# A change to a kernel

A Trainium2 kernel in raw Bass. Each change is traced through the code before it is run; then its result is given, and at the end why.

## The inputs

From the reference program:

~~~python
D_MODEL = 1024
BATCH = 1
SEQ = 256
DEPTH = 2
N_HEADS = 8
N_KV_HEADS = 2
HEAD_DIM = 64
Q_PER_KV = N_HEADS // N_KV_HEADS
ATTN_WIDTH = N_HEADS * HEAD_DIM
KV_WIDTH = N_KV_HEADS * HEAD_DIM
N_BRANCH = 3
CMP_LEN = 32
CMP_STRIDE = 16
CMP_HIDDEN = 128
SEL_LEN = 64
SEL_TOPK = 16
N_LOCAL_SEL = 2
WINDOW = 512
Q_BLOCK = 64
CONV_WIDTH = D_MODEL // 2
CONV_KERNEL = 31
MIX_WIDTH = ATTN_WIDTH + CONV_WIDTH
IN_WIDTH = ATTN_WIDTH + 6 * KV_WIDTH + N_HEADS * N_BRANCH + 2 * CONV_WIDTH
ROPE_THETA = 500000.0
ROPE_DIM = HEAD_DIM // 4
D_FF = 7 * D_MODEL // 2
N_EXPERTS = 8
TOP_K = 2
MOE_BLOCK = 128
EPS = 1e-6
GRID_W = 64
CTX_LEN = 256
N_MIXERS = 4
ROPE_THETA_2 = 10000.0
NEG_INF = -1e30
Q_BLOCK_2 = 128
D_FF_2 = -(-(8 * D_MODEL) // (3 * 256)) * 256
SWA_HEADS = D_MODEL // HEAD_DIM
SWA_KV_HEADS = 4
SWA_WINDOW = 128
NA_HEADS = D_MODEL // HEAD_DIM
NA_KH = 8
NA_KW = 16
NA_QCB = 16
NA_SLAB = 2 * NA_KW
POOL_WINDOWS = (2, 4, 8, 16)
POOL_GROUPS = len(POOL_WINDOWS)
def setup_inputs(seed=0):
    out = dict(first_inputs(seed))
    for name, value in second_inputs(seed + 1).items():
        if name != "x":
            out[name + "_2"] = value
    return out
def setup_inputs(seed=0):
    import zlib
    import numpy as np
    out = dict(_drawn_inputs(seed))
    spreads = {}
    factors = {'q_norm_g': 5.591,
     'k_norm_g': 4.055,
     'cmp_pos_k': 7.355,
     'conv_ln_b': 3.106,
     'b_ada_2': 6.117,
     'g_mix_2': 8.0,
     'g_ffn_2': 3.683,
     'swa_g_q_2': 8.0,
     'swa_g_k_2': 8.0,
     'swa_sink_2': 8.0,
     'na_g_q_2': 8.0,
     'na_g_k_2': 8.0,
     'na_rpb_2': 8.0}
    for name, (base, spread) in spreads.items():
        noise = np.random.default_rng([zlib.crc32(name.encode()), seed]).standard_normal(out[name].shape)
        drawn = base * np.exp(spread * noise) if base else spread * noise
        out[name] = jnp.asarray(drawn.astype(out[name].dtype))
    for name, factor in factors.items():
        out[name] = (out[name] * factor).astype(out[name].dtype)
    return out
~~~

## The kernel

This version passes the check below. Parts that the changes do not touch are left out, as marked.

~~~python
import math
from contextlib import ExitStack
import numpy as np
import concourse.bass as bass
from concourse import mybir
F32 = mybir.dt.float32
I32 = mybir.dt.int32
U32 = mybir.dt.uint32
ALU = mybir.AluOpType
ACT = mybir.ActivationFunctionType
AX = mybir.AxisListType
P = 128
S = 256
QT = S // P
D = 1024
KC = D // P
HD = 64
EPS = 1e-6
NEG = -1e30
TINY = float(np.finfo(np.float32).tiny)
# ... lines 21 to 27 stand in the diff
COLW = 256
SLOTS = 6
# ... lines 30 to 32 left out
HALVES = ((0, 512), (2048, 384))
MOE_SLOTS = 10
# ... lines 35 to 42 stand in the diff
       "x0 x1 nc x2 q0 x3 x4 q1 c4 x5 c5 x6 kx0 c6 kc0 x7 c7 x8 kx1 c8 kc1 x9 c9 x10 c10 c11 x11".split())
QKV_TILES = ((4, 0, 1, 2, 3, 5), tuple(range(12)))
# ... lines 45 to 88 left out
def free(a, dims, off=0):
    return bass.AP(tensor=a.tensor, offset=a.offset + off, ap=[list(a.ap[0])] + dims)
# ... lines 91 to 98 left out
        self.bias = more.get("bias", False)
# ... lines 100 to 115 left out
def first_batches():
    out = []
    for qt in range(QT):
        for a in (0, 2):
            heads = both_sides(a)
            sides = [64 * (j % 2) for j in range(4)]
            for br, nk in ((0, NCMP), (1, P * (qt + 1)), (2, P * (qt + 1))):
                out.append(Batch(qt, heads, [pair_heads(h) for h in heads], [(0, c) for c in sides], nk,
                                 "cmp" if br == 0 else ("slc", "win")[br - 1], (br, sides),
                                 "cmp" if br == 0 else "causal", (a // 2, a // 2 + 2), gate=br))
    return out
# ... lines 127 to 145 left out
def scalar_banks():
    out, n = [], 0
    def vector(count):
        nonlocal n
        n += count
    def scalar(count=1):
        nonlocal n
        for _ in range(count):
            out.append(n % 2)
            n += 1
    def attend(batches, conv=False):
        if batches[0].gate is None:
            out.append(n % 2)
            return
        for i, b in enumerate(batches):
            for t_ in range(b.nkc):
                scalar() if t_ % 2 else vector(1)
            if conv and i in CONV_SUMS:
                vector(1)
# ... lines 165 to 172 stand in the diff
        for item in QKV[i]:
            if item[0] in "xc":
# ... lines 175 to 181 left out
def build(nc, a, out):
    ctx = ExitStack()
    with ctx:
        def sb(name, shape, dt=F32):
            return ctx.enter_context(nc.sbuf_tensor(name, shape, dt))
        def sem(name):
            return ctx.enter_context(nc.semaphore(name))
# ... lines 189 to 199 left out
        gates_sigmoid = sem("gates_sigmoid")
# ... lines 201 to 203 left out
        conv_diagonal = sem("conv_diagonal")
        conv_multiplied = sem("conv_multiplied")
        conv_taken = sem("conv_taken")
# ... lines 207 to 209 left out
        kcm_ready = sem("kcm_ready")
# ... lines 211 to 220 left out
        probT_ready = sem("probT_ready")
# ... lines 222 to 234 left out
        qT_ready = sem("qT_ready")
        qk_ready = sem("qk_ready")
# ... lines 237 to 248 left out
        root_in = sem("root_in")
# ... lines 250 to 279 left out
        root_out = sem("root_out")
# ... lines 281 to 322 left out
        big = sb("big", [P, QT * 3072])
        bigc = sb("bigc", [P, QT * 2048])
        work = sb("work", [P, QT * D])
        prob = sb("prob", [P, 2 * 4 * 512])
# ... lines 327 to 329 left out
        kT = sb("kT", [P, 8 * 2 * S])
        biasb = sb("biasb", [P, 2 * 4 * S])
# ... lines 332 to 341 left out
        colA = sb("colA", [P, 104])
# ... lines 343 to 346 left out
        gain1 = sb("gain1", [P, 2 * 4 * HD])
# ... lines 348 to 350 left out
        w2 = sb("w2", [P, 2 * 2 * HD])
# ... lines 352 to 355 left out
        cos1 = sb("cos1", [P, 24])
        sin1 = sb("sin1", [P, 24])
        rpb = biasb[0:16, 0:NDR * SKW]
        small = sb("small", [P, 256])
        hid = sb("hid", [P, 2 * 60])
        kcm = work[0:16, 1536:1792]
        kcT = sb("kcT", [P, 16])
# ... lines 363 to 373 left out
        pacc = ctx.enter_context(nc.psum_tensor("pacc", [P, 2048], F32))
        pt = [ctx.enter_context(nc.psum_tensor(f"pt{i}", [P, 512], F32)) for i in range(2)]
        po = ctx.enter_context(nc.psum_tensor("po", [P, 512], F32))
# ... lines 377 to 389 left out
        hTv = hT[:, :].rearrange("p (k t) -> p k t", k=KC)
        hTcv = hTc.rearrange("p (k t) -> p k t", k=KC)
        wv = work[:, :].rearrange("p (t n) -> p t n", t=QT)
        qTv = qT[:, :].rearrange("p (c t) -> p c t", c=8)
# ... lines 394 to 419 left out
        DOWN_PARTS = 6
# ... lines 421 to 427 left out
        qkz = big[:, 0:QT * 12 * HD].rearrange("p (t h d) -> p t h d", t=QT, h=12)
        sqv = work[:, 0:QT * 12 * HD].rearrange("p (t h d) -> p t h d", t=QT, h=12)
        val1 = big[:, 1536:2048].rearrange("p (t n) -> p t n", t=QT)
        ug = big[:, 2048:4096].rearrange("p (c t) -> p c t", c=8)
        padded = big[:, 4096:4096 + CC * (S + TAPS - 1)].rearrange("p (c t) -> p c t", c=CC)
        kvp = bigc[:, 0:1024].rearrange("p (w v t) -> p w v t", w=2, v=2)
        blk = bigc[:, 1024:1984].rearrange("p (w i v n) -> p w i v n", w=2, i=16, v=2)
        y = bigc[:, 1984:3008].rearrange("p (c t) -> p c t", c=CC)
        y2 = bigc[:, 3008:4032].rearrange("p (c t) -> p c t", c=CC)
        mixed = big[:, 3072:5120].rearrange("p (k t) -> p k t", k=KC)
# ... lines 438 to 445 stand in the diff
        w_in = [W["w_in"][i] for i in range(2)]
        w_out = [W["w_out"][i] for i in range(2)]
# ... lines 448 to 454 left out
        def ada_tile(w, n):
            group, part = divmod(n, KC // 2)
            return w[256 * part:256 * part + 256, D * group:D * group + D].rearrange("(a p) n -> p a n", p=P), ("row", D)
        stream = []
        for l in range(2):
            mods = iter(range(24))
# ... lines 461 to 467 stand in the diff
                    stream.append(("tile", w.rearrange("(i p) h -> p i h", p=P), ("cmp", P)))
                else:
                    stream.append(("tile",) + col_tile(w_in[l], *IN_TILE[item]))
            for n in mods:
# ... lines 472 to 484 left out
        for item in stream:
# ... lines 486 to 515 left out
        COL = {}
# ... lines 517 to 546 left out
            def due(name, k=1):
                seen[name] = seen.get(name, 0) + k
                return seen[name]
            return due
        def attention_view(b, which):
            c, base = b.k[which]
            hi = base + HD
# ... lines 554 to 561 left out
        def value_view(b, which, kc, layer1):
            br, cols = b.v
# ... lines 564 to 688 left out
        def _(pe):
# ... lines 690 to 698 left out
            def bank():
                n = pos["t"]
                pos["t"] += 1
                return pt[n % 2], bank_filled[n % 2], n // 2 + 1, bank_emptied[n % 2]
            ada_at = [0]
            def ada_tiles(count):
                for _ in range(count):
                    group, part = divmod(ada_at[0], KC // 2)
# ... lines 707 to 733 left out
            def transpose(dst, src, n=P):
                return pe.transpose(dst, src, ident[0:n, 0:n])
# ... lines 736 to 749 left out
            def token_tile(w, n, src, ready=None, into=None):
# ... lines 751 to 753 left out
                for q in range(QT):
                    if ready is not None:
                        ready(q)
                    for k in range(KC):
                        ins = pe.matmul(t[:, q * 256:q * 256 + n], src[:, k, q * P:q * P + P], w[:, k, 0:n],
                                        start=(k == 0), stop=(k == KC - 1))
                        if k == 0:
                            behind(ins)
# ... lines 762 to 767 left out
            def behind(ins):
                if owed[0]:
# ... lines 770 to 776 stand in the diff
                for b in batches:
                    exps.append(exps[-1] + 4 + b.sink)
                pos["taken"], pos["exps"] = taken0 + len(batches), exps[-1]
                order = [None]
                def turn_into(s):
# ... lines 782 to 784 left out
                    if s >= 3:
                        pe.wait_ge(turn_free[b], pos.get(("turned", b), 0))
                    elif b:
# ... lines 788 to 805 left out
                def turn(i):
# ... lines 807 to 809 left out
                    for t_ in range(b.nkc):
# ... lines 811 to 816 left out
                        for n, (j, kc) in enumerate(blocks):
                            if b.gate is None and kc == 0:
                                pe.wait_ge(exp_done, exps[i] + j + 1)
# ... lines 820 to 825 left out
                def output(i):
# ... lines 827 to 848 left out
                    if b.gate is None:
                        pe.wait_ge(roots_ready, due("roots_ready"))
                        for j in b.sides():
                            half, col = b.out_at(j)
                            share = den[:, 24 + (i % 4) * 4 + j:25 + (i % 4) * 4 + j]
                            ins = pe.matmul(po[half:half + HD, S + col:S + col + P], free(share, [[0, HD]]), ident,
                                            start=True, stop=True, skip_group_check=True)
# ... lines 856 to 858 left out
                if beside is not None:
                    beside()
                scores(1)
# ... lines 862 to 867 stand in the diff
                    turn(i)
                    if i + lead + 1 <= last:
                        scores(i + lead + 1)
                    if i < mods:
                        ada_tiles(1)
                    if conv is not None:
                        conv(i)
# ... lines 875 to 878 left out
            def project_out(src, res, conv=False, beside=None):
# ... lines 880 to 902 left out
            def ffn(src, groups, fresh):
# ... lines 904 to 912 left out
                def first_group():
                    tiles = [slot_view(n0 + j, ("col", COLW)) for j in range(2)]
                    for q in range(QT):
                        turned_half(fresh, q)
                        for cc in range(2):
                            lo = (q ^ cc) * P
# ... lines 919 to 926 left out
                            if q == 1:
                                ins.then_inc(gate_up_done[cc], 1)
                def gate_up(i):
# ... lines 930 to 933 left out
                    if i == 3:
                        for cc in range(2):
                            pe.wait_ge(act_ready[cc], f + 1)
# ... lines 937 to 955 left out
                def down(g):
# ... lines 957 to 970 left out
                    for m in order:
# ... lines 972 to 977 left out
                        ins = pe.matmul(down_bank[m][:, 0:512], left[m], right[m], start=(g == 0), stop=(g == groups - 1),
                                        skip_group_check=True)
# ... lines 980 to 1086 left out
            def moe_dense():
# ... lines 1088 to 1119 left out
                with pe.Fori(0, NE) as e:
# ... lines 1121 to 1128 left out
                    for h in range(2):
                        for t in range(7):
                            arrived(e, ("d", h, t, 0))
                            for i in range(4):
                                for q in range(QT):
                                    o = (2 * q + h) * 512
                                    pe.matmul(pacc[:, o:o + 512], wide(4 * t + i)[:, q * P:q * P + P],
                                              moe_view(("d", h, t, 0))[:, i, :], start=False, stop=True,
                                              skip_group_check=True)
# ... lines 1138 to 1173 left out
            def turn_heads(src, width, first, nheads, part=None):
                for q in range(QT):
                    for c4 in range(0, nheads // 2, 4) if part is None else (4 * part,):
# ... lines 1177 to 1182 left out
                        for k in range(m):
                            cc = c4 + k
# ... lines 1185 to 1206 left out
            def behind_experts():
                for i in range(2):
# ... lines 1209 to 1221 left out
                    for item in QKV[i][:-1]:
# ... lines 1223 to 1232 left out
                        elif i == 0:
                            pe.wait_ge(heads_ready, {"kc": 1, "kx": 5, "q0": 7, "q1": 9}[item])
# ... lines 1235 to 1238 left out
                        else:
                            pe.wait_ge(heads_ready, 10 + {"q0": 2, "q1": 4, "kx0": 7, "kc0": 8, "kx1": 11, "kc1": 12}[item])
# ... lines 1241 to 1246 left out
                    pe.wait_ge(qT_ready, due("qT_ready"))
                    attention(swa_batches(False) if i == 0 else na_batches(), layer1=(i == 1),
                              beside=lambda: project(QKV[i][-1]))
# ... lines 1250 to 1252 left out
                    mixer_end(i, 0, hTv, xv)
                    if i == 0:
                        pe.wait_ge(qT_ready, due("qT_ready"))
                        attention(swa_batches(True), behind_sums=True)
# ... lines 1257 to 1263 stand in the diff
                        continue
                    if item == "cols":
# ... lines 1266 to 1279 stand in the diff
                            pe.wait_ge(blocks_ready, due("blocks_ready"))
                        which = int(item[3])
# ... lines 1282 to 1284 left out
                        for i in range(16):
                            ins = pe.matmul(t[0:30, 0:P], blk[:, which, i, :, :], w[:, i, :], start=(i == 0), stop=(i == 15))
                            if i == 0:
                                behind(ins)
# ... lines 1289 to 1343 left out
                    else:
                        t, filled, uses, emptied = bank()
                        pe.wait_ge(emptied, uses)
                        for q in range(QT) if fresh is not None else [None]:
                            lo, hi = (0, S) if q is None else (q * P, q * P + P)
# ... lines 1349 to 1359 left out
                def conv_sums(i):
                    if i not in CONV_SUMS:
                        return
                    if i == CONV_SUMS[0]:
# ... lines 1364 to 1367 left out
                    pe.wait_ge(emptied, uses)
                    for cc in range(CC):
# ... lines 1370 to 1397 stand in the diff
                project_out(hTv, xv, conv=True)
                if l == 1:
                    for i in range(SLOTS + 1):
                        pe.sem_inc(slot_free[i], 1)
                if l == 0:
                    ffn(hTv, FF1 // COLW, xv)
# ... lines 1404 to 1437 left out
        def _(act):
# ... lines 1439 to 1450 left out
            def root(v):
                act.wait_ge(root_in, due("root_in"))
                act.activation(v, v, ACT.Sqrt).then_inc(root_out, 1)
            mods = [0]
            def mod_rows(count):
                for _ in range(count):
                    n, part = divmod(mods[0], KC // 2)
                    mods[0] += 1
                    if part == KC // 2 - 1:
# ... lines 1460 to 1464 left out
            def head_squares():
                n = stats[0]
                stats[0] += 1
                act.wait_ge(heads_filled, n + 1)
# ... lines 1469 to 1475 stand in the diff
                    b = batches[i]
                    act.wait_ge(odd_filled, due("odd_filled"))
                    if b.gate is None:
# ... lines 1479 to 1488 left out
                def exp(i, j):
# ... lines 1490 to 1493 left out
                    act.activation(prob[:, o:o + b.nk], prob[:, o:o + b.nk], ACT.Exp, scale=-1.0,
                                   bias=den[:, 8 + (i % 4) * 4 + j:9 + (i % 4) * 4 + j],
# ... lines 1496 to 1499 left out
                def copy_shares(i):
                    act.wait_ge(output_done, due("output_done"))
                    if batches[i].gate is None:
                        act.activation(chunks[:, 0:S], po[:, S:2 * S], ACT.Copy).then_inc(shares_copied, 1)
                for j in range(4):
                    exp(0, j)
                for j in range(4):
                    exp(1, j)
                lead = batches[0].ahead
                for i, b in enumerate(batches):
                    if i and batches[i - 1].gate is None:
                        copy_shares(i - 1)
# ... lines 1512 to 1518 left out
                    if b.nkc > 1:
# ... lines 1520 to 1526 stand in the diff
                    copy_shares(last)
                else:
                    due("output_done", sum(b.gate == 2 for b in batches))
            group0 = [0]
            def ffn(groups):
# ... lines 1532 to 1534 left out
                for cc in range(2):
                    act.wait_ge(gate_up_done[cc], f + 1)
                    act.activation(silu[:, cc * S:cc * S + S], pt[cc][:, 0:S], ACT.Silu).then_inc(silu_ready[cc], 1)
# ... lines 1538 to 1549 left out
            def experts():
                X = pacc[:, 0:512]
                gate_bank = [pacc[:, 512 * i:512 * i + 512] for i in range(3)] * 2
                def expert(e, between=None):
# ... lines 1554 to 1563 left out
                    for h in range(2):
                        act.wait_ge(y_done, e * 2 + (h + 1))
                        act.wait_ge(y_free, e * 2 + (h + 1))
                        act.activation(ysum[0:CAP, h, :], (X, pt[0])[h][0:CAP, :], ACT.Copy).then_inc(y_copied, 1)
# ... lines 1568 to 1587 left out
            for l in range(2):
                lead = FRONT[l].index("u0")
                mod_rows(FRONT[l][:lead].count("ada"))
                if l:
# ... lines 1592 to 1616 stand in the diff
                        act.wait_ge(vector_setup, ANGLES_IN)
                        act.activation(ang[:, 24:72], ang[:, 24:72], ACT.Sin).then_inc(sines, 1)
                    elif item == "u3":
                        act.wait_ge(u_ready, due("u_ready"))
                        act.activation(ug[:, 4:8, :], ug[:, 4:8, :], ACT.Sigmoid).then_inc(conv_gate, 1)
                    elif item[0] in "qs":
# ... lines 1623 to 1625 left out
                        if item[0] == "q":
                            act.activation(sqv[:, :, j:j + 7:2, :], src, ACT.Square).then_inc(qk_squared, 1)
                        else:
# ... lines 1629 to 1643 stand in the diff
                    ins = act.activation(hTv[:, CC + cc, :], y[:, cc, :], ACT.Silu,
                                         scale=colA[:, COL["conv_ln_g"] + CC * l + cc:COL["conv_ln_g"] + CC * l + cc + 1],
                                         bias=colA[:, COL["conv_ln_b"] + CC * l + cc:COL["conv_ln_b"] + CC * l + cc + 1])
# ... lines 1647 to 1672 left out
        def _(ve):
# ... lines 1674 to 1677 left out
            def link(ins):
                chain[0] += 1
                ins.then_inc(vector_chain, 1)
                ve.wait_ge(vector_chain, chain[0])
            def go(ins):
                chain[0] += 1
                ins.then_inc(vector_chain, 1)
            def settle():
                ve.wait_ge(vector_chain, chain[0])
            def tell(name, k=1):
                settle()
                ve.sem_inc(name, k)
            def bank():
                n = pos["t"]
                pos["t"] += 1
                fills[n % 2] += 1
                return pt[n % 2], bank_filled[n % 2], fills[n % 2], bank_emptied[n % 2]
# ... lines 1695 to 1699 left out
            def root():
                tell(root_in)
                ve.wait_ge(root_out, due("root_out"))
# ... lines 1703 to 1739 left out
            def head_norm(z, n, gains, at, sq):
                link(ve.tensor_tensor(sq, z, z, ALU.mult))
                r = small[0:z.shape[0], at:at + n]
                link(ve.tensor_reduce(r, sq, AX.X, ALU.add))
                link(ve.tensor_scalar(r, r, 1.0 / HD, EPS, ALU.mult, ALU.add))
                link(ve.reciprocal(r, r))
# ... lines 1746 to 1751 stand in the diff
                for n in reversed(shape):
                    dims.insert(0, [k, n])
                    k *= n
                t = [free(ropet[0:np_, 256 * j:256 * j + 1], dims) for j in range(4)]
                go(ve.tensor_tensor(t[0], x1, cos, ALU.mult))
                go(ve.tensor_tensor(t[1], x2, sin, ALU.mult))
                go(ve.tensor_tensor(t[2], x2, cos, ALU.mult))
                go(ve.tensor_tensor(t[3], x1, sin, ALU.mult))
                settle()
# ... lines 1761 to 1767 stand in the diff
                    ve.wait_ge(scores_done, due("scores_done"))
                    if b.bias:
# ... lines 1770 to 1772 left out
                    for j in range(4):
# ... lines 1774 to 1777 left out
                        def scaled(lo, hi, other, start):
                            into, out_of = prob[:, o + lo:o + hi], pacc[:, raw + lo:raw + hi]
                            if len(other.shape) == 3:
                                into, out_of = [v.rearrange("p (a k) -> p a k", a=2) for v in (into, out_of)]
# ... lines 1782 to 1844 left out
                def result(b):
# ... lines 1846 to 1854 left out
                    tell(output_taken)
                shift(0)
                if beside is not None:
                    beside()
                shift(1)
                gated = batches[0].gate is not None
                if not gated:
# ... lines 1862 to 1868 stand in the diff
                        shift(i + lead)
                    take_even(i, 0)
                    if i and batches[i - 1].gate in (None, 2):
                        result(batches[i - 1])
# ... lines 1873 to 1877 left out
                    elif i < last:
# ... lines 1879 to 1884 left out
            def ffn(src, groups):
# ... lines 1886 to 1948 left out
                for cc in range(2):
                    ve.wait_ge(silu_ready[cc], f + 1)
# ... lines 1951 to 1961 left out
            def ffn_sum(dst, gates=None, apart=None):
                f = group0[0] - 1
                n0, _, _, _, groups = ffn_plan[f]
                part = DOWN_PARTS * f
                first, u2, u4, u3 = [probT[:, 512 * j:512 * j + 512] for j in range(4)]
                def add(q):
                    total = apart[q] if apart else wv[:, 0, :]
                    low, high = total[:, 0:512], total[:, 512:1024]
                    if q == 0:
                        ve.wait_ge(down_copied, f + 1)
                        ve.wait_ge(down_part, part + 2)
                        go(ve.tensor_tensor(low, first, down_bank[2][:, 0:512], ALU.add))
                        ve.wait_ge(down_part, part + 3)
                        link(ve.tensor_tensor(u2, first, down_bank[6], ALU.add))
                        ve.sem_inc(down_freed, 1)
                        ve.wait_ge(down_part, part + 4)
                        link(ve.tensor_tensor(u4, u2, down_bank[5], ALU.add))
                        ve.wait_ge(down_part, part + 5)
                        link(ve.tensor_tensor(high, u4, down_bank[3], ALU.add))
                    else:
                        ve.wait_ge(down_part, part + 6)
# ... lines 1983 to 2028 left out
            def moe_sparse():
# ... lines 2030 to 2076 left out
                def expert(e, last=False):
# ... lines 2078 to 2090 left out
                    if not last:
                        ve.tensor_copy(hcur, big[:, bass.ds((e + 1) * EW, EW)]).then_inc(h_current, 1)
# ... lines 2093 to 2250 left out
            for l in range(2):
# ... lines 2252 to 2257 left out
                def taps(count):
                    for k in range(tap_at[0], min(TAPS, tap_at[0] + count)):
                        for cc in [c for c in range(CC) if c != TENSOR_CHANNEL]:
                            wk = convv[:, cc, l * TAPS + k:l * TAPS + k + 1]
                            src = padded[:, cc, k:k + S]
                            if k == 0:
                                o = COL["conv_b"] + CC * l + cc
                                go(ve.tensor_scalar(y[:, cc, :], src, wk, colA[:, o:o + 1], ALU.mult, ALU.add))
                            else:
                                go(ve.scalar_tensor_tensor(out=y[:, cc, :], in0=src, scalar=wk, in1=y[:, cc, :],
                                                           op0=ALU.mult, op1=ALU.add))
                        settle()
                    tap_at[0] += count
# ... lines 2271 to 2284 left out
                def take_front(item):
# ... lines 2286 to 2306 left out
                    elif item == "w2":
                        go(ve.tensor_copy(kcm[0:NCMP, :], t[0:NCMP, 0:256]))
                    elif item[0] == "c":
                        go(ve.tensor_copy(turned_in[0:30, P * j:P * j + P], t[0:30, 0:P]))
                    elif item == "ht":
                        go(ve.tensor_copy(hid[:, 0:60], t[:, 0:60]))
                    elif item == "g":
                        go(ve.tensor_copy(turned_in[0:24, :], t[0:24, 0:S]))
# ... lines 2315 to 2326 stand in the diff
                        make_angles()
                        continue
                    if item == "kv":
                        take_keys_values()
                        ve.wait_ge(conv_gate, due("conv_gate"))
                        link(ve.tensor_tensor(padded[:, :, TAPS - 1:], ug[:, 0:4, :], ug[:, 4:8, :], ALU.mult))
# ... lines 2333 to 2335 left out
                    if item == "u3" and l == 0:
                        angles_ready()
                    if item == "u3":
# ... lines 2339 to 2389 stand in the diff
                        if i == 3:
                            ve.wait_ge(conv_taken, l + 1)
                            ve.sem_inc(conv_ready, 1)
                    elif i == CONV_SUMS[0]:
                        t, filled, uses, emptied = bank()
                        ve.wait_ge(filled, uses)
                        link(ve.scalar_tensor_tensor(out=y, in0=free(t[:, 0:1], [[0, CC], [1, S]]), scalar=-1.0 / CW,
# ... lines 2397 to 2399 left out
                    elif i == CONV_SUMS[1]:
                        t, filled, uses, emptied = bank()
                        ve.wait_ge(filled, uses)
                        link(ve.tensor_scalar(y2[:, 0, :], t[:, 0:S], 1.0 / CW, EPS, ALU.mult, ALU.add))
                        ve.sem_inc(emptied, 1)
# ... lines 2405 to 2411 stand in the diff
                if l == 1:
                    ve.wait_ge(ada_done, 1)
# ... lines 2414 to 2418 left out
                norm(gains("ffn_norm_g", l), None, hTv, add_sum(xv, 1), early=True)
                if l == 0:
                    ffn(hTv, FF1 // COLW)
# ... lines 2422 to 2628 left out
~~~

## The check

Each version is built for the chip and then run in the instruction-level simulator with its race detector on. The run must end, and the outputs must be finite and agree with the reference within bounds. A version can fail by a data race, a semaphore race, a deadlock, NaN or inf, wrong values, a read of memory that it has not written, or a refusal by the build. The simulator fills memory that was never written with NaN and refuses most reads of bytes that still belong to an earlier tile.

## Change 1, to the kernel above

~~~diff
--- before.py
+++ after.py
@@ -21,7 +21,9 @@
 NCMP = 15
 TAPS = 31
 TENSOR_CHANNEL = 3
-DIAGONALS = 8
+DIAGONALS = 16
+TAPS_AT_ONCE = 8
+EARLY_HEADS = 10
 CW = 512
 CC = CW // P
 AW = 512
@@ -35,8 +37,8 @@
 MODS_EARLY = 12
 STRIPS = 4
 CONV_SUMS = (5, 9)
-FRONT = ("u0 ada u1 ada cols u2 ada ada u3 ada ada kv ada q0 ada q1 ada cmp0 s0 ada cmp1 cv cv ada ht s1 w2 cv g cv ada gt".split(),
-         "u0 ada u1 ada u2 ada u3 ada kv ada ada q0 ada ada q1 ada cmp0 s0 ada cmp1 cv cv ada ht s1 w2 cv g cv ada gt".split())
+FRONT = ("u0 ada u1 ada cols u2 ada ada u3 ada ada kv ada q0 ada q1 ada cmp0 s0 ada cmp1 cv cv ada ht g s1 w2 hq ada gt hk hc".split(),
+         "u0 ada u1 ada u2 ada u3 ada kv ada ada q0 ada ada q1 ada cmp0 s0 ada cmp1 cv cv ada ht g s1 w2 hq ada gt hk hc".split())
 IN_TILE = {"q0": (0, 256), "q1": (256, 256), "kv": (512, 256), "s0": (768, 256), "s1": (1024, 256), "g": (1280, 24),
            "u0": (1304, 256), "u1": (1560, 256), "u2": (1816, 256), "u3": (2072, 256)}
 QKV = ("c4 c0 c1 nx c2 x4 x0 kc x1 kx x2 q0 x3 c3 c5 q1 x5".split(),
@@ -165,8 +167,7 @@
     vector(1)
     for l in range(2):
         for item in FRONT[l]:
-            scalar() if item[0] in "qs" else vector({"kv": 2, "cols": 3, "ada": 0, "cv": 0}.get(item, 1))
-        vector(3 + 1)
+            scalar() if item[0] in "qs" else vector({"kv": 2, "cols": 3, "ada": 0, "cv": 0, "hq": 2}.get(item, 1))
         attend(first_batches(), conv=True)
     vector(2 + 20)
     for i in range(2):
@@ -438,8 +439,9 @@
         spread = [pacc[:, 1024:1536], pacc[:, 1536:2048], po[:, :], pada[:, :]]
         choice = work[:, 1024:1056].rearrange("p (t c e) -> p t c e", t=QT, c=2)
         turned_in = prob[0:32, 0:2 * P]
-        diagonals = prob[:, 2048 - DIAGONALS * P:2048].rearrange("p (s n) -> p s n", s=DIAGONALS)
+        diagonals = biasb[:, 0:DIAGONALS * P].rearrange("p (s n) -> p s n", s=DIAGONALS)
         glog = small[:, 0:QT * 24].rearrange("p (t n) -> p t n", t=QT)
+        head_roots = small[:, 64:88].rearrange("p (t h) -> p t h", t=QT)
         w2v = w2[:, :].rearrange("p (l w d) -> p l w d", l=2, w=2)
         convv = convw[:, :].rearrange("p (c n) -> p c n", c=CC)
         W = {n: a[n] for n in a}
@@ -461,7 +463,7 @@
             for item in FRONT[l]:
                 if item == "ada":
                     stream.append(("tile",) + ada_tile(w_ada[l], next(mods)))
-                elif item in ("w2", "cols", "ht", "gt", "cv"):
+                elif item in ("w2", "cols", "ht", "gt", "cv", "hq", "hk", "hc"):
                     continue
                 elif item in ("cmp0", "cmp1"):
                     w = W[("cmp_w1_k", "cmp_w1_v")[int(item[3])]][l]
@@ -770,7 +772,7 @@
                     ins.then_inc(tile_used, owed[0])
                     owed[0] = 0
                 return ins
-            def attention(batches, layer1=False, mods=0, beside=None, conv=None, behind_sums=False):
+            def attention(batches, layer1=False, mods=0, beside=None, conv=None, behind_sums=False, meanwhile=None):
                 last = len(batches) - 1
                 taken0 = pos.get("taken", 0)
                 exps = [pos.get("exps", 0)]
@@ -862,6 +864,8 @@
                 lead = batches[0].ahead
                 if lead == 2:
                     scores(2)
+                if meanwhile is not None:
+                    meanwhile()
                 for i in range(last + 1):
                     if i:
                         output(i - 1)
@@ -1257,7 +1261,17 @@
                         mixer_end(0, 1, mixed, xcv, beside=turn_ahead)
             for l in range(2):
                 fresh = xv
-                taps_at = 0
+                taps_at = [0]
+                def multiply_taps():
+                    for k in range(taps_at[0], min(TAPS, taps_at[0] + TAPS_AT_ONCE)):
+                        pe.wait_ge(conv_diagonal, l * TAPS + k + 1)
+                        ins = pe.matmul(po[:, S:2 * S], diagonals[:, k % DIAGONALS, :], padded[:, TENSOR_CHANNEL, k:k + S],
+                                        start=(k == 0), stop=(k == TAPS - 1), skip_group_check=True)
+                        ins.then_inc(conv_multiplied, 1)
+                    taps_at[0] += TAPS_AT_ONCE
+                def rest_of_taps():
+                    multiply_taps()
+                    multiply_taps()
                 for item in FRONT[l]:
                     if item == "ada":
                         ada_tiles(1)
@@ -1266,14 +1280,35 @@
                         turn_columns()
                         continue
                     if item == "cv":
-                        if taps_at == 0:
+                        if taps_at[0] == 0:
                             pe.wait_ge(conv_padded, l + 1)
-                        for k in range(taps_at, min(TAPS, taps_at + DIAGONALS)):
-                            pe.wait_ge(conv_diagonal, l * TAPS + k + 1)
-                            ins = pe.matmul(po[:, 0:S], diagonals[:, k % DIAGONALS, :], padded[:, TENSOR_CHANNEL, k:k + S],
-                                            start=(k == 0), stop=(k == TAPS - 1))
-                            ins.then_inc(conv_multiplied, 1)
-                        taps_at += DIAGONALS
+                        multiply_taps()
+                        continue
+                    if item == "hq":
+                        pe.wait_ge(qk_ready, due("qk_ready"))
+                        for q in range(QT):
+                            t, filled, uses, emptied = bank()
+                            pe.wait_ge(emptied, uses)
+                            for cc in range(4):
+                                ins = transpose(t[:, cc * P:cc * P + P], qkz[:, q, 2 * cc:2 * cc + 2, :])
+                                if cc == 0:
+                                    behind(ins)
+                            ins.then_inc(filled, 1)
+                        continue
+                    if item == "hk":
+                        pe.wait_ge(qk_ready, due("qk_ready"))
+                        t, filled, uses, emptied = bank()
+                        pe.wait_ge(emptied, uses)
+                        for br in range(2):
+                            for q in range(QT):
+                                ins = transpose(t[:, br * S + q * P:br * S + q * P + P], qkz[:, q, 8 + 2 * br:10 + 2 * br, :])
+                        ins.then_inc(filled, 1)
+                        continue
+                    if item == "hc":
+                        pe.wait_ge(kcm_ready, due("kcm_ready"))
+                        t, filled, uses, emptied = bank()
+                        pe.wait_ge(emptied, uses)
+                        transpose(t[:, 0:NCMP], kcm[0:NCMP, 0:P], NCMP).then_inc(filled, 1)
                         continue
                     if item in ("cmp0", "cmp1"):
                         if item == "cmp0":
@@ -1370,28 +1405,8 @@
                         ins = pe.matmul(t[:, 0:S], cst("ones"), (y if i == CONV_SUMS[0] else y2)[:, cc, :],
                                         start=(cc == 0), stop=(cc == CC - 1))
                     ins.then_inc(filled, 1)
-                pe.wait_ge(qk_ready, due("qk_ready"))
-                for q in range(QT):
-                    t, filled, uses, emptied = bank()
-                    pe.wait_ge(emptied, uses)
-                    for cc in range(4):
-                        ins = transpose(t[:, cc * P:cc * P + P], qkz[:, q, 2 * cc:2 * cc + 2, :])
-                        if cc == 0:
-                            behind(ins)
-                    ins.then_inc(filled, 1)
-                t, filled, uses, emptied = bank()
-                pe.wait_ge(emptied, uses)
-                for br in range(2):
-                    for q in range(QT):
-                        ins = transpose(t[:, br * S + q * P:br * S + q * P + P], qkz[:, q, 8 + 2 * br:10 + 2 * br, :])
-                ins.then_inc(filled, 1)
-                pe.wait_ge(kcm_ready, due("kcm_ready"))
-                t, filled, uses, emptied = bank()
-                pe.wait_ge(emptied, uses)
-                transpose(t[:, 0:NCMP], kcm[0:NCMP, 0:P], NCMP).then_inc(filled, 1)
                 pe.wait_ge(qT_ready, due("qT_ready"))
-                pe.wait_ge(conv_taken, l + 1)
-                attention(first_batches(), mods=24 - MODS_EARLY, conv=conv_sums)
+                attention(first_batches(), mods=24 - MODS_EARLY, conv=conv_sums, meanwhile=rest_of_taps)
                 if l == 1:
                     turn_mod(48 // (KC // 2) - 1).then_inc(ada_done, 1)
                 pe.wait_ge(mixed_attn, due("mixed_attn"))
@@ -1469,7 +1484,7 @@
                 o = (n % 2) * 512
                 act.activation(work[:, o:o + 512], pt[passing_bank()][:, :], ACT.Square).then_inc(heads_squared, 1)
                 root(small[:, 8 * n:8 * n + 8])
-            def exps(batches, mods_beside=0, conv=False):
+            def exps(batches, mods_beside=0, conv=None):
                 last = len(batches) - 1
                 order = turn_order(passing_bank()) if batches[0].gate is None else None
                 def take_odd(i, t_):
@@ -1520,7 +1535,12 @@
                         act.sem_inc(probT_odd, 1)
                     if i < mods_beside:
                         mod_rows(1)
-                    if conv and i == CONV_SUMS[0] + 2:
+                    if conv is not None and i == 1:
+                        o = COL["conv_b"] + CC * conv + TENSOR_CHANNEL
+                        act.wait_ge(conv_multiplied, (conv + 1) * TAPS)
+                        act.activation(y[:, TENSOR_CHANNEL, :], po[:, S:2 * S], ACT.Identity, bias=colA[:, o:o + 1])\
+                           .then_inc(conv_taken, 1)
+                    if conv is not None and i == CONV_SUMS[0] + 2:
                         act.wait_ge(conv_stage, due("conv_stage"))
                         act.activation(y2, y, ACT.Square).then_inc(conv_squared, 1)
                 if batches[last].gate is None:
@@ -1592,25 +1612,21 @@
                     norm_stats(xv)
                 taps_at = [0]
                 def make_diagonals():
-                    for k in range(taps_at[0], min(TAPS, taps_at[0] + DIAGONALS)):
+                    for k in range(taps_at[0], min(TAPS, taps_at[0] + TAPS_AT_ONCE)):
                         used = l * TAPS + k + 1 - DIAGONALS
                         if used > 0:
                             act.wait_ge(conv_multiplied, used)
                         act.activation(diagonals[:, k % DIAGONALS, :], ident, ACT.Copy,
                                        scale=convv[:, TENSOR_CHANNEL, l * TAPS + k:l * TAPS + k + 1]).then_inc(conv_diagonal, 1)
-                    taps_at[0] += DIAGONALS
+                    taps_at[0] += TAPS_AT_ONCE
                 for item in FRONT[l][lead:]:
                     if item == "kv":
                         if l == 0:
                             act.wait_ge(vector_setup, COLUMNS_IN)
                         make_diagonals()
-                    elif item == "cv" and taps_at[0] < TAPS:
                         make_diagonals()
                     elif item == "cv":
-                        o = COL["conv_b"] + CC * l + TENSOR_CHANNEL
-                        act.wait_ge(conv_multiplied, (l + 1) * TAPS)
-                        act.activation(y[:, TENSOR_CHANNEL, :], po[:, 0:S], ACT.Identity, bias=colA[:, o:o + 1])\
-                           .then_inc(conv_taken, 1)
+                        make_diagonals()
                     elif item == "ada":
                         mod_rows(1)
                     elif item == "u2" and l == 0:
@@ -1629,15 +1645,16 @@
                             act.activation(sqv[:, :, 8 + 2 * j:10 + 2 * j, :], src[:, :, 0:2, :], ACT.Square)\
                                .then_inc(qk_squared, 1)
                         if item == "s1":
-                            root(small[:, 64:88])
+                            root(head_roots[:, :, EARLY_HEADS:12])
                     elif item == "w2":
                         root(small[0:NCMP, 96:98])
                     elif item == "ht":
                         act.wait_ge(hidden_raw, due("hidden_raw"))
                         act.activation(hid[:, 60:120], hid[:, 0:60], ACT.Gelu_apprx_tanh).then_inc(hidden_ready, 1)
+                        root(head_roots[:, :, 0:EARLY_HEADS])
                 act.wait_ge(gate_logits, due("gate_logits"))
                 act.activation(glog, glog, ACT.Sigmoid).then_inc(gates_sigmoid, 1)
-                exps(first_batches(), 24 - MODS_EARLY, conv=True)
+                exps(first_batches(), 24 - MODS_EARLY, conv=l)
                 root(y2[:, 0, :])
                 act.wait_ge(conv_stage, due("conv_stage"))
                 for cc in range(CC):
@@ -1746,6 +1763,20 @@
             def head_scale(z, n, at):
                 r = small[0:z.shape[0], at:at + n]
                 link(ve.tensor_tensor(z, z, free(r, [[1, n], [0, HD]]), ALU.mult))
+            def head_statistics(lo, hi):
+                r = head_roots[:, :, lo:hi]
+                link(ve.tensor_reduce(r, sqv[:, :, lo:hi, :], AX.X, ALU.add))
+                link(ve.tensor_scalar(r, r, 1.0 / HD, EPS, ALU.mult, ALU.add))
+                link(ve.reciprocal(r, r))
+                tell(root_in)
+            def finish_head_part(lo, hi):
+                ve.wait_ge(root_out, due("root_out"))
+                n = hi - lo
+                part = qkz[:, :, lo:hi, :]
+                link(ve.tensor_tensor(part, part, free(head_roots[:, :, lo:hi], [[12, QT], [1, n], [0, HD]]), ALU.mult))
+                rotate(part[:, :, :, 0:8], part[:, :, :, 8:16], free(cos1[:, 0:1], [[8, QT], [0, n], [1, 8]]),
+                       free(sin1[:, 0:1], [[8, QT], [0, n], [1, 8]]), (QT, n, 8))
+                ve.sem_inc(qk_ready, 1)
             def rotate(x1, x2, cos, sin, shape):
                 np_ = x1.shape[0]
                 dims, k = [], 1
@@ -1761,7 +1792,7 @@
                 go(ve.tensor_tensor(x1, t[0], t[1], ALU.subtract))
                 go(ve.tensor_tensor(x2, t[2], t[3], ALU.add))
                 settle()
-            def attention(batches, beside=None, into=hTv, conv=None):
+            def attention(batches, beside=None, into=hTv, conv=None, around_shares=None):
                 last = len(batches) - 1
                 def shift(i):
                     b = batches[i]
@@ -1862,7 +1893,9 @@
                     bank_log.append(pos["t"] % 2)
                     order = turn_order(pos["t"] % 2)
                 if gated:
+                    around_shares(0)
                     shares(0)
+                    around_shares(1)
                 lead = batches[0].ahead
                 for i, b in enumerate(batches):
                     if 1 < i + lead <= last:
@@ -2315,12 +2348,31 @@
                     else:
                         go(ve.tensor_copy(glog, t[:, 0:48].rearrange("p (t n) -> p t n", t=QT)))
                     tell(emptied)
-                z = big[:, 0:QT * 12 * HD].rearrange("p (h d) -> p h d", d=HD)
-                sq = work[:, 0:QT * 12 * HD].rearrange("p (h d) -> p h d", d=HD)
                 kz = kcm[0:NCMP, 0:128].rearrange("p (h d) -> p h d", d=HD)
-                TAPS_AFTER = {"kv": 4, "q0": 5, "q1": 5, "cmp0": 3, "s0": 4, "ht": 3}
+                TAPS_AFTER = {"kv": 4, "q0": 5, "q1": 5, "cmp0": 3, "s0": 4, "cmp1": 2, "ht": 3}
                 for item in FRONT[l][lead:]:
                     if item in ("ada", "cv"):
+                        continue
+                    if item == "hq":
+                        for q in range(QT):
+                            t, filled, uses, emptied = bank()
+                            ve.wait_ge(filled, uses)
+                            go(ve.tensor_copy(qTv[:, 0:4, q * P:q * P + P], t[:, :].rearrange("p (c t) -> p c t", c=4)))
+                            tell(emptied)
+                        finish_head_part(EARLY_HEADS, 12)
+                        continue
+                    if item == "hk":
+                        t, filled, uses, emptied = bank()
+                        ve.wait_ge(filled, uses)
+                        go(ve.tensor_copy(kT[:, 0:512], t[:, :]))
+                        tell(emptied)
+                        continue
+                    if item == "hc":
+                        t, filled, uses, emptied = bank()
+                        ve.wait_ge(filled, uses)
+                        go(ve.tensor_copy(kcT[:, 0:NCMP], t[:, 0:NCMP]))
+                        tell(emptied)
+                        ve.sem_inc(qT_ready, 1)
                         continue
                     if item == "cols":
                         take_columns()
@@ -2339,51 +2391,33 @@
                         tell(u_ready)
                     elif item == "cmp1":
                         tell(hidden_rows)
+                        head_statistics(0, EARLY_HEADS)
                     elif item == "ht":
                         tell(hidden_raw)
                     elif item == "s1":
-                        r = small[:, 64:88]
-                        link(ve.tensor_reduce(r, sq, AX.X, ALU.add))
-                        link(ve.tensor_scalar(r, r, 1.0 / HD, EPS, ALU.mult, ALU.add))
-                        link(ve.reciprocal(r, r))
-                        tell(root_in)
+                        head_statistics(EARLY_HEADS, 12)
                     elif item == "w2":
                         head_norm(kz, 2, None, 96, work[0:NCMP, 1792:1920].rearrange("p (h d) -> p h d", d=HD))
                         tell(root_in)
                     elif item == "g":
                         tell(gate_rows_in)
-                        ve.wait_ge(root_out, due("root_out"))
-                        head_scale(z, 24, 64)
-                        for q in range(QT):
-                            rotate(qkz[:, q, :, 0:8], qkz[:, q, :, 8:16], free(cos1[:, 8 * q:8 * q + 1], [[0, 12], [1, 8]]),
-                                   free(sin1[:, 8 * q:8 * q + 1], [[0, 12], [1, 8]]), (12, 8))
-                        ve.sem_inc(qk_ready, 1)
-                        def take_queries(q):
-                            t, filled, uses, emptied = bank()
-                            ve.wait_ge(filled, uses)
-                            go(ve.tensor_copy(qTv[:, 0:4, q * P:q * P + P], t[:, :].rearrange("p (c t) -> p c t", c=4)))
-                            tell(emptied)
                     elif item == "gt":
                         tell(gate_logits)
+                        ve.wait_ge(root_out, due("root_out"))
+                        head_scale(kz, 2, 96)
+                        link(ve.tensor_tensor(kz, kz, free(gain1[0:NCMP, 256 * l + 192:256 * l + 193], [[0, 2], [1, HD]]),
+                                              ALU.mult))
+                        rotate(kz[:, :, 0:8], kz[:, :, 8:16], free(cos1[0:NCMP, 16:17], [[0, 2], [1, 8]]),
+                               free(sin1[0:NCMP, 16:17], [[0, 2], [1, 8]]), (2, 8))
+                        ve.sem_inc(kcm_ready, 1)
                     taps(TAPS_AFTER.get(item, 0))
-                ve.wait_ge(root_out, due("root_out"))
-                head_scale(kz, 2, 96)
-                link(ve.tensor_tensor(kz, kz, free(gain1[0:NCMP, 256 * l + 192:256 * l + 193], [[0, 2], [1, HD]]), ALU.mult))
-                rotate(kz[:, :, 0:8], kz[:, :, 8:16], free(cos1[0:NCMP, 16:17], [[0, 2], [1, 8]]),
-                       free(sin1[0:NCMP, 16:17], [[0, 2], [1, 8]]), (2, 8))
-                ve.sem_inc(kcm_ready, 1)
-                take_queries(0)
-                take_queries(1)
-                t, filled, uses, emptied = bank()
-                ve.wait_ge(filled, uses)
-                go(ve.tensor_copy(kT[:, 0:512], t[:, :]))
-                tell(emptied)
-                t, filled, uses, emptied = bank()
-                ve.wait_ge(filled, uses)
-                go(ve.tensor_copy(kcT[:, 0:NCMP], t[:, 0:NCMP]))
-                tell(emptied)
-                ve.wait_ge(gates_sigmoid, due("gates_sigmoid"))
-                ve.sem_inc(qT_ready, 1)
+                    if item == "ht":
+                        finish_head_part(0, EARLY_HEADS)
+                def gates_and_taps(part):
+                    if part == 0:
+                        ve.wait_ge(gates_sigmoid, due("gates_sigmoid"))
+                    else:
+                        taps(3)
                 def conv_beside(i):
                     if i < 4:
                         taps(2)
@@ -2405,7 +2439,7 @@
                     elif i == CONV_SUMS[1] + 1:
                         link(ve.reciprocal(y2[:, 0, :], y2[:, 0, :]))
                         ve.sem_inc(root_in, 1)
-                attention(first_batches(), conv=conv_beside)
+                attention(first_batches(), conv=conv_beside, around_shares=gates_and_taps)
                 ve.wait_ge(root_out, due("root_out"))
                 link(ve.tensor_tensor(y, y, free(y2[:, 0, 0:1], [[0, CC], [1, S]]), ALU.mult))
                 ve.sem_inc(conv_stage, 1)
~~~

### Trace

1. Hunks in order.
   - Constants: `DIAGONALS` 8→16, plus new `TAPS_AT_ONCE=8` and `EARLY_HEADS=10`.
   - `FRONT`: `g` moves before `s1`, two `cv` are dropped, `hq hk hc` are added.
   - `scalar_banks`: `hq` counts 2, and `vector(3 + 1)` goes.
   - `diagonals` moves from `prob` to `biasb`; `head_roots` names `small[:, 64:88]`.
   - The stream skips the new items.
   - PE attention gains `meanwhile`. Taps move from `po[:, 0:S]` to `po[:, S:2S]`, half of them inside attention. Query/key transposes move into FRONT, and `pe.wait_ge(conv_taken, l + 1)` is removed.
   - ACT: the `po` evacuation moves into `exps` at `i == 1`; head roots split in two.
   - VE: statistics and rotation split 10 + 2; `gates_sigmoid` wait and taps move to `around_shares`.

2. Bank count. Old tail: two query banks, one key, one `kc`, so 4. New: `hq` 2, `hk` 1, `hc` 1. `"hq"[0]` is `h`, so it is not taken for a scalar item. PE and VE both call `bank()` twice, once and once in the same FRONT order. The parity list agrees.

3. Diagonal space. 16·128 = 2048 columns; `biasb` is `2 * 4 * S` = 2048. It fits exactly. `rpb` aliases `biasb[0:16, ...]`; where `rpb` is filled is left out, so that overlap cannot be decided here.

4. Diagonal ring. ACT at `kv` makes k = 0..15, first `cv` 16..23, second `cv` 24..30. PE multiplies 0..7 and 8..15 at its two `cv`, then 16..23 and 24..30 in `rest_of_taps`. For l=0, k=16, ACT waits `conv_multiplied` ≥ 1; k=23 waits 8; k=30 waits 15. PE reaches 16 inside FRONT without needing k ≥ 16, so no cycle. For l=1, k=0, the wait is 31+1-16 = 16, long met; k=15 waits 31. Reuse is ordered, at l=1 by ACT's `exps` wait for all 31 taps of layer 0.

5. Head pieces. ACT squares: `q0`/`q1` give heads 0..7, `s0` gives 8, 9, `s1` gives 10, 11. `head_statistics(0, 10)` at `cmp1` follows `s0` in FRONT, and `(10, 12)` is at `s1`. Where VE waits for `qk_squared` is left out. The `[[12, QT], [1, n], [0, HD]]` view steps 12 per token tile, matching `head_roots`' t-stride. Rotation needs 2·10·8 = 160 elements of a 256-element scratch piece. `cos1` reaches 8+7 = 15 of 24. Shapes hold.

6. Could the roots cross or block? VE raises `root_in` at `cmp1`, `s1`, `w2`; ACT roots at `ht`, `s1`, `w2`; VE waits at `ht`, `hq`, `gt`. At `ht`, VE tells `hidden_raw` before `finish_head_part`, so ACT's gelu and root can run. The first wait takes the early root, the second the late root, the third the compression root. They pair one to one.

7. PE/VE cycle test. PE `hq` needs `qk_ready` 1, raised at VE `ht`. Two banks are filled, VE copies them, then finishes heads 10..11 and raises 2. PE does `ada`, `gt`, then `hk` with `qk_ready` 2. VE `gt` raises `kcm_ready`, PE `hc` consumes it, VE copies `kcT` and raises `qT_ready`. Everything advances.

8. VE taps: 4+5+5+3+4+2+3 = 26, then `taps(3)` gives 29, then `taps(2)` at i=0 gives 31. Later calls have empty ranges. `conv_ready` at i == 3 follows `conv_taken`, so `y` channel 3 is complete before it is consumed.

9. Gates: `gates_sigmoid` is now awaited after `shift(0)` and `shift(1)` but before `shares(0)`. ACT raises it before entering `exps`, so there is no cycle. Whether shift reads a gate is in left-out lines; the printed `scaled` takes raw scores from `pacc` into `prob`.

10. Now `po`. Old order: all taps, ACT read, `conv_taken`, then PE attention. New PE order: scores 0, 1 (2 when lead is 2), 15 remaining taps into `po[:, S:2*S]`, `turn(0)`, a score, then at i=1 `output(0)`. ACT reads in `exps` at `i == 1`: `act.wait_ge(conv_multiplied, (conv + 1) * TAPS)`, then `act.activation(y[:, TENSOR_CHANNEL, :], po[:, S:2 * S], ...)`. The wait orders taps before the read. What orders the read before the next PE write of `po`?

11. Does gated output write `po`? The body of `output` is only partly printed. For ungated batches, shares go to `po[half:half+HD, S+col:S+col+P]`, the second half, which implies results in the first half. The removed wait stood directly before attention, and the taps then used `po[:, 0:S]`. The move to columns S..2S fits results landing in columns 0..S. `po` is `[P, 512]` F32, 2 KiB per partition: one bank. Disjoint columns remain one bank and share quadrants.

12. Any indirect edge? PE `output(0)` needs batch 0's turned blocks. Batch 0 has one key chunk, even, taken by VE `take_even(0, 0)`; batch 1 (nk=128) likewise. So no ACT odd copy at i=1 gates them. If lead is 2, ACT at i=1 is due to handle `exp(3)`, which needs VE `shift(3)` and PE `scores(3)`; PE issues those at i=0, before `output(0)`. Then ACT's read and PE's `output(0)` are both free to run. `output(1)` comes after `turn(1)`, whose exponentials were issued before ACT's loop, so that one is unordered too. With lead 1 the printed edges do not order it either. The only waiter on `conv_taken` left in print is VE at i == 3, after both outputs may have been issued.

13. Is that a fault? The Trainium skill's PSUM page says a TensorE write and a ScalarE read of one bank and quadrant collide even on disjoint columns, and that the hardware neither arbitrates nor stalls. The bank must be guarded by a semaphore. None remains in the printed code.

14. Accumulation itself: `start=(k == 0)` clears the bank's bits once. No output matmul comes between taps 0 and 30 on PE, since `meanwhile` precedes the loop, and matmuls complete in program order. A later `start=True` clears bits, not data, so tap sums survive. Values would stand if no collision occurred.

15. Weighing. Banks, counters, the diagonal ring and head splitting close. Some places rest on left-out lines, among them the `rpb` load and the full body of `output`. The strongest fault is the ACT read of `po[:, S:2*S]` beside PE's attention outputs into the same bank, after the `conv_taken` wait was removed. It should appear as a PSUM bank conflict in the first attention. A pass remains possible if a left-out line orders the pair or the detector goes by bytes. The forecast is a data race.

Verdict before the run: it fails with a data race (chance of passing: 36 in 100).

### Result

The version failed with a data race.

~~~text
PsumBankConflict: PSUM bank conflict (core 0): Activation READ(po) and the earlier PE WRITE(po) both use PSUM bank 6, partitions 0-31, and nothing orders them: the earlier instruction is PE instruction #406 and engine Activation is only synchronized with PE instructions through #395.
Prior Instruction I-1573 :  PE Matmult wait:S[probT_ready]>=1 out=[dt.float32@po_set:[[512, 128], [1, 256]]] in=[dt.float32@const_set:[[2222, 128], [1, 256]], dt.float32@const_set+2094:[[2222, 128], [0, 128]]] start_tensor_calc=True stop_tensor_calc=True tile_size=(128, 128) tile_position=(0, 0) 
Current Instruction I-19082 : ACT Activation wait:S[conv_multiplied]>=31 out=[dt.float32@bigc_set+2752:[[4096, 128], [1, 256]]] in=[dt.float32@po_set+256:[[512, 128], [1, 256]], dt.float32@colA_set+35:[[104, 128], [1, 1]], 1, 0] func=ActivationFunctionType.Identity  update:S[conv_taken]++1
~~~

## Trying a fix

Steps 10 to 13 found this. PE #406 starts `output(0)` (likely, as it waits `probT_ready`>=1); the ACT read of `po+256` knows PE only through #395. PE must wait `conv_taken` before that output. Reading at `i == 0` keeps ACT from first needing `shift(lead + 1)`.

~~~diff
--- before.py
+++ after.py
@@ -868,4 +868,6 @@
                     meanwhile()
                 for i in range(last + 1):
+                    if i == 1 and meanwhile is not None:
+                        pe.wait_ge(conv_taken, due("conv_taken"))
                     if i:
                         output(i - 1)
@@ -1536,5 +1538,5 @@
                     if i < mods_beside:
                         mod_rows(1)
-                    if conv is not None and i == 1:
+                    if conv is not None and i == 0:
                         o = COL["conv_b"] + CC * conv + TENSOR_CHANNEL
                         act.wait_ge(conv_multiplied, (conv + 1) * TAPS)
~~~

Every attention write to `po` now follows the ACT read, once per layer, so the counts are 1 and 2. All taps and `turn(0)` precede the new wait, and ACT's turn 0 has one key chunk and a first `mod_rows` part, so no cycle shows in print. A left-out wait in turn 0 could still deadlock. The larger risk is a hidden second fault, such as `rpb` or bias writes meeting the diagonals in `biasb`. Chance of passing: 66 in 100.

The patched version passed the check.

The pass confirms that the `conv_taken` wait before `output(0)` orders the pair; the patched version was not run on a chip. It cures the fault and keeps the late taps. `output(0)` can no longer overlap the ACT read, an overlap that the bank rule forbids. Moving the read to `i == 0` was not tested alone. Whether it was needed cannot be decided in print: PE issues `scores(lead + 1)` at `i == 0`, before the new wait, and what else the later shift waits for is left out.

## Why change 1 failed

The deciding rule is the PSUM page's: guard by bank × quadrant, not by address. The two column halves of `po` are one 2 KiB bank, so moving the taps to `po[:, S:2 * S]` gave no protection. Before the change `pe.wait_ge(conv_taken, l + 1)`, directly before attention, held every attention write behind the ACT read.

A run on a chip could be harmed: the same page measures a TensorE write against a ScalarE read in one bank and quadrant as `PSUM_COLLISION`, with wrong data read.

The trace in hindsight. The forecast was right, by the true cause, and steps 10 to 13 decided it. Step 11 inferred the result columns from ungated code because most of the body of `output` is left out; the message shows a PE write to columns 0 to 255, as inferred. Step 12's account of `exp(3)` rested on left-out lines. Step 15's two escapes are closed: no left-out line orders the pair, and the detector goes by bank. The patched version clears step 3's `rpb` doubt for the simulator only.

To carry over. When a PSUM evacuation moves to run beside matmuls, look for an order, by a direct wait or through a chain of waits, between the evacuation and the next TensorE write to that bank and quadrant; disjoint columns of one bank do not replace it.
